# A change to a kernel

A Trainium2 kernel in Tile. Each change is traced through the code before it is run; then its result is given, and at the end why.

## The inputs

From the reference program:

~~~python
D_MODEL = 1024
BATCH = 1
SEQ = 2048
DEPTH = 1
CHUNK = 64
HEAD_DIM = 64
D_RWKV = 512
D_ATT = 512
D_MIX = D_RWKV + D_ATT
N_RWKV_HEADS = D_RWKV // HEAD_DIM
N_ATT_HEADS = D_ATT // HEAD_DIM
LORA_W = 64
LORA_A = 64
N_LEFT_CHUNKS = 8
BAND = (N_LEFT_CHUNKS + 1) * CHUNK
REL_CLIP = 128
N_REL = CHUNK + REL_CLIP
RMS_EPS = 1e-6
GN_EPS = 64e-5
D_SHIFT = 4 * D_RWKV + LORA_W + LORA_A
D_IN = D_SHIFT + 4 * D_ATT
kernel_name = 'hybrid_rwkv7_chunkattn_adaln_trunk'
_drawn_inputs = setup_inputs
def setup_inputs(seed: int = 0) -> dict:
    key = jax.random.key(seed)
    ks = jax.random.split(key, 22)
    n = lambda i, shape: jax.random.normal(ks[i], shape, jnp.float32)
    L = DEPTH
    return {
        'x': n(0, (BATCH, SEQ, D_MODEL)),
        'c': n(1, (BATCH, D_MODEL)),
        'norm_g': 1.0 + 0.1 * n(2, (L, D_MODEL)),
        'w_ada': n(3, (L, D_MODEL, 3 * D_MODEL)) * (0.5 * D_MODEL ** -0.5),
        'b_ada': 0.02 * n(4, (L, 3 * D_MODEL)),
        'w_in': n(5, (L, D_MODEL, D_IN)) * (D_MODEL ** -0.5),
        'mu_shift': jax.random.uniform(ks[6], (L, D_SHIFT), jnp.float32),
        'w0': -1.0 + 0.5 * n(7, (L, D_RWKV)),
        'w2': n(8, (L, LORA_W, D_RWKV)) * (0.5 * LORA_W ** -0.5),
        'a0': 0.5 * n(9, (L, D_RWKV)),
        'a2': n(10, (L, LORA_A, D_RWKV)) * (0.5 * LORA_A ** -0.5),
        'k_k': 0.85 + 0.05 * n(11, (L, D_RWKV)),
        'k_a': 1.0 + 0.05 * n(12, (L, D_RWKV)),
        'r_k': 0.1 * n(13, (L, N_RWKV_HEADS, HEAD_DIM)),
        'lnx_g': 1.0 + 0.1 * n(14, (L, D_RWKV)),
        'lnx_b': 0.02 * n(15, (L, D_RWKV)),
        'q_norm_g': 1.0 + 0.1 * n(16, (L, HEAD_DIM)),
        'k_norm_g': 1.0 + 0.1 * n(17, (L, HEAD_DIM)),
        'rel_bias': 0.5 * n(18, (L, N_ATT_HEADS, N_REL)),
        'w_out': n(19, (L, D_MIX, D_MODEL)) * (D_MIX ** -0.5),
    }
def setup_inputs(seed=0):
    import zlib
    import numpy as np
    out = dict(_drawn_inputs(seed))
    spreads = {}
    factors = {'b_ada': 4.614,
     'w2': 5.488,
     'k_k': 40.344,
     'k_a': 7.012,
     'lnx_g': 5.127,
     'lnx_b': 27.27,
     'q_norm_g': 8.0,
     'k_norm_g': 8.0,
     'rel_bias': 8.0}
    for name, (base, spread) in spreads.items():
        noise = np.random.default_rng([zlib.crc32(name.encode()), seed]).standard_normal(out[name].shape)
        drawn = base * np.exp(spread * noise) if base else spread * noise
        out[name] = jnp.asarray(drawn.astype(out[name].dtype))
    for name, factor in factors.items():
        out[name] = (out[name] * factor).astype(out[name].dtype)
    return out
~~~

## The kernel

This version passes the check below. Parts that the changes do not touch are left out, as marked.

~~~python
import math
from contextlib import ExitStack, nullcontext
import numpy as np
import concourse.bass as bass
import concourse.tile as tile
from concourse import mybir
F32 = mybir.dt.float32
F32R = mybir.dt.float32r
BF16 = mybir.dt.bfloat16
AF = mybir.ActivationFunctionType
ALU = mybir.AluOpType
AX = mybir.AxisListType
PSUM = bass.MemoryType.PSUM
DRAM = bass.MemoryType.DRAM
P = 128
TCARGS = dict(schedule_with_timeline_sim=True)
S = 2048
D = 1024
KT = D // P
NP = 4
TA = 512
TR = 256
NCB = TR // 64
C0 = math.exp(-0.5)
BIG = 1e30
SC = {}
# ... lines 27 to 31 left out
NSC = _o
F0, F1, NPRE = 0, 0.95, 1
CS = {}
# ... lines 35 to 38 left out
NCS = _o
NCP = CS["ma"][0]
# ... lines 41 to 54 left out
def body(tc, nc, x, xT, wi, wadaT, wo, sc, cst, bx, w2, a2, cb, eyes, outT):
    ctx = ExitStack()
    with ctx:
        pool = lambda name, st=ctx, **k: st.enter_context(tc.tile_pool(name=name, **k))
# ... lines 59 to 62 left out
        y_d = dp.tile([NP, P, S], F32, name="y_d")
        ar_d = dp.tile([NP, P, 2 * S], F32, name="ar_d")
        kb_d = dp.tile([NP, P, 2 * S], F32, name="kb_d")
        bv_d = dp.tile([NP, P, S], F32, name="bv_d")
        v_d = dp.tile([NP, P, S], F32, name="v_d")
        sg_d = dp.tile([NP, P, S], F32, name="sg_d")
        sct = cp.tile([P, NSC], F32, name="sct")
        nc.sync.dma_start(out=sct, in_=sc)
        cs = cp.tile([P, NCP], F32, name="cs")
# ... lines 72 to 74 left out
        C = lambda n: cs[:, CS[n][0]:CS[n][1]]
        ident = C("ident")
        dv = cp.tile([P, 44], F32, name="dv")
        _d = [0]
        def derived(w):
            o = _d[0]
            _d[0] += w
            return dv[:, o:o + w]
        nhalf = cp.tile([P, 16], F32, name="nhalf")
        nc.gpsimd.memset(nhalf, -0.5)
        def sub(eng, out, full, hi):
            eng.tensor_tensor(out=out, in0=full, in1=hi.bitcast(F32), op=ALU.subtract)
        def split_half(src, q):
            raw = wx.tile([P, 512], F32, name="raw", tag="raw", bufs=3)
            nc.sync.dma_start(out=raw, in_=src[:, q * 512:(q + 1) * 512])
            hi = wx.tile([P, 512], F32R, name="whi", tag="whi", bufs=3)
            nc.scalar.copy(out=hi, in_=raw)
            lo = wx.tile([P, 512], F32R, name="wlo", tag="wlo", bufs=3)
            sub(nc.gpsimd, lo, raw, hi)
            return hi, lo
        def gemm_k(ps, w, h, k, kw, first, last):
            (wh, wl), (hh, hl) = w, h
            f = slice(kw * P, kw * P + P)
            nc.tensor.matmul(ps, lhsT=wh[:, f], rhs=hh[:, k, :], start=first, stop=False)
            nc.tensor.matmul(ps, lhsT=wh[:, f], rhs=hl[:, k, :], start=False, stop=False)
            nc.tensor.matmul(ps, lhsT=wl[:, f], rhs=hh[:, k, :], start=False, stop=last)
        def gemm(ps, src, h):
            ws = [split_half(src, q) for q in range(2)]
            for k in range(KT):
                gemm_k(ps, ws[k // 4], h, k, k % 4, k == 0, k == KT - 1)
        modv = cp.tile([P, 24], F32, name="modv")
        wcall = cp.tile([P, NP, S // 64], F32, name="wcall")
        def mod_part(wp, sil, ms):
            for m in ms:
                w = wp.tile([P, D], F32, name="wada", bufs=7)
                nc.sync.dma_start(out=w, in_=wadaT[m])
                nc.vector.tensor_tensor_reduce(out=w, in0=w, in1=sil, scale=1.0, scalar=0.0, op0=ALU.mult, op1=ALU.add,
                                               accum_out=modv[:, m:m + 1])
                nc.vector.tensor_tensor(out=modv[:, m:m + 1], in0=modv[:, m:m + 1], in1=col("bada", m), op=ALU.add)
# ... lines 114 to 116 left out
def q_setup(tc, nc, e):
    eyes, pool, dp, C, ar_d, kb_d, y_d = (e[k] for k in ("eyes", "pool", "dp", "C", "ar_d", "kb_d", "y_d"))
    wo, xT, outT, psp, modv, split_half, gemm_k, sub = (e[k] for k in ("wo", "xT", "outT", "psp", "modv", "split_half", "gemm_k", "sub"))
    xa_d = dp.tile([KT, P, S], F32, name="xa_d")
    rq = pool("rq", e["ctx"], bufs=1, side="right")
    NB = S // TR
    l_d = dp.tile([NB, NCB * 2 * 8, 32, 32], F32, name="l_d")
    xt_d = dp.tile([NB, NCB * 2 * 8, 32, 32], F32, name="xt_d")
    blk_st = {}
    pace = [None]
    def load2(name, src, b):
        o = rq.tile([P, NP, NCB, 2, 64], F32, name=name, bufs=2)
        nc.sync.dma_start(out=o.rearrange("p k a b c -> p k (a b c)"),
                          in_=src[:, :, 2 * b * TR:2 * (b + 1) * TR].rearrange("k p t -> p k t"))
        return o
    def diag(b, q, blk):
        o = 64 - 64 * q + 32 * blk
        return blk_st[b]["g"][o:o + 32, :, q::2, 64 + 32 * blk:96 + 32 * blk]
    def dview(d, b, q, blk):
        return d[b].rearrange("(c k h q) s t -> k q s c h t", c=NCB, k=2, q=2)[blk, q]
    def prefetch(b):
        blk_st[b] = dict(ar=load2("ar", ar_d, b), kb=load2("kb", kb_d, b))
    def qmat(b, psa):
# ... lines 140 to 142 left out
        ar, kb = s_["ar"], s_["kb"]
        g = rq.tile([P, NCB, 8, P], F32, name="g", bufs=2)
# ... lines 145 to 158 left out
    def inv(b):
        lt = rq.tile([P, 32, 32], F32, name="lt", bufs=1)
        xt = rq.tile([P, 16, 32], F32, name="xtt", bufs=1)
# ... lines 162 to 167 left out
        pd = rq.tile([P, 512], F32, name="pd", bufs=1)
# ... lines 169 to 182 left out
    def y_att(b):
        yh = rq.tile([P, 4, 512], F32R, name="yh", bufs=1)
        yl = rq.tile([P, 4, 512], F32R, name="yl", bufs=1)
        for k in range(4):
            r = rq.tile([P, 512], F32, name="yraw", bufs=2)
            nc.sync.dma_start(out=r, in_=y_d[k, :, b * 512:b * 512 + 512])
            nc.scalar.copy(out=yh[:, k, :], in_=r)
            sub(nc.gpsimd, yl[:, k, :], r, yh[:, k, :])
        return yh, yl
    def output(b, half, y=None, t0=0, n=512):
# ... lines 193 to 197 left out
        for m in range(KT):
            w = split_half(wo[m], half)
            xt = rq.tile([P, 512], F32, name="xres", bufs=3)[:, 0:n]
            nc.sync.dma_start(out=xt, in_=src[m, :, tsl])
            ps = psp.tile([P, 512], F32, name="ps_out", tag="pj")[:, 0:n]
            for k in range(4):
                with (tc.issue_after(pace[0].ins) if pace[0] is not None else nullcontext()):
                    gemm_k(ps, w, (yh, yl), k, k, k == 0, k == 3)
                if k == 1:
                    yield
            nc.vector.scalar_tensor_tensor(out=xt, in0=ps, scalar=modv[:, 16 + m:17 + m], in1=xt, op0=ALU.mult, op1=ALU.add)
            nc.gpsimd.dma_start(out=dst[m, :, tsl], in_=xt)
            yield
    return dict(st=blk_st, qmat=qmat, inv=inv, output=output, pace=pace)
def seq(*gs):
    for g in gs:
        yield from g
def run(*items):
    N = 60
    done = [0] * len(items)
    for i in range(1, N + 1):
        for j, (g, n, f0, f1) in enumerate(items):
            want = int(n * min(1.0, max(0.0, (i / N - f0) / (f1 - f0))) + 1e-6)
            while done[j] < want:
                next(g, None)
                done[j] += 1
def drain(g):
    for _ in g:
        pass
def phase_a(tc, nc, e):
    x, xT, wi, bx, cst, cb, w2, a2 = (e[k] for k in ("x", "xT", "wi", "bx", "cst", "cb", "w2", "a2"))
    C, col, cols, ident, derived = (e[k] for k in ("C", "col", "cols", "ident", "derived"))
    g1, modv, wcall, nhalf, psp, wx, pool = (e[k] for k in ("g1", "modv", "wcall", "nhalf", "psp", "wx", "pool"))
    y_d, ar_d, kb_d, bv_d, v_d, sg_d = (e[k] for k in ("y_d", "ar_d", "kb_d", "bv_d", "v_d", "sg_d"))
    gemm, mod_part, sub = (e[k] for k in ("gemm", "mod_part", "sub"))
    st = ExitStack()
    with st:
# ... lines 235 to 239 left out
        def W(name):
            return ap.tile([P, 520], F32, name=name, tag="w", bufs=10)[:, 0:512]
        def pst(name):
            return ps_t.tile([P, 512], F32, name=name, tag="pt")
        def psm(name):
            return pst(name)
        def TT(o, i0, i1, eng=nc.vector):
            eng.tensor_tensor(out=o, in0=i0, in1=i1, op=ALU.mult)
        def TS(eng, o, i, a, b):
            eng.tensor_scalar(out=o, in0=i, scalar1=a, scalar2=b, op0=ALU.mult, op1=ALU.add)
        c8 = lambda t: t.rearrange("p (c t) -> p c t", t=64)
        def bcast_t(name, rb):
            pr = pst(name)
            for i in range(4):
                nc.tensor.transpose(pr[:, i * P:(i + 1) * P], rb[:, i * P:(i + 1) * P], ident)
            return pr
        def load_x(b):
            ss = ap.tile([P, 8], F32, name="ss", bufs=2)
            for i in range(8):
                xt = ap.tile([P, 512], F32, name="xt", tag="xt", bufs=2)
                nc.sync.dma_start(out=xt, in_=x[4 * b + i // 2, :, (i % 2) * 512:(i % 2) * 512 + 512])
                nc.scalar.activation(xt, xt, AF.Square, accum_out=ss[:, i:i + 1])
            s4 = ap.tile([P, 4], F32, name="s4", bufs=2)
            nc.vector.tensor_tensor(out=s4, in0=ss[:, 0::2], in1=ss[:, 1::2], op=ALU.add)
            nc.vector.tensor_scalar(out=s4, in0=s4, scalar1=1.0 / D, scalar2=1e-6, op0=ALU.mult, op1=ALU.add)
            r4 = ap.tile([P, 4], F32, name="r4", bufs=2)
            nc.gpsimd.tensor_tensor(out=r4, in0=s4, in1=nhalf[:, 0:4], op=ALU.pow)
            rb = W("rbx")
            nc.scalar.copy(out=rb.rearrange("p (a b) -> p a b", b=P), in_=r4.unsqueeze(2).broadcast_to([P, 4, P]))
            return rb
        def finish_x(rb):
            pr = bcast_t("ps_rx", rb)
            rsb = W("rsb")
            nc.scalar.copy(out=rsb, in_=pr)
            return rsb
        def build_k(b, k, rsb, h):
            hh, hl = h
            t = W("hx")
            nc.sync.dma_start(out=t, in_=xT[k, :, b * TA:b * TA + TA])
            nc.vector.scalar_tensor_tensor(out=t, in0=t, scalar=g1[:, k:k + 1], in1=rsb, op0=ALU.mult, op1=ALU.mult)
            nc.scalar.activation(hh[:, k, :], t, AF.Identity, bias=modv[:, k:k + 1])
            nc.vector.scalar_tensor_tensor(out=hl[:, k, :], in0=t, scalar=modv[:, k:k + 1], in1=hh[:, k, :].bitcast(F32),
                                           op0=ALU.add, op1=ALU.subtract)
        def h_tiles():
            return (ap.tile([P, KT, 512], F32R, name="hh"), ap.tile([P, KT, 512], F32R, name="hl"))
        def build_h(b, rb):
            rsb = finish_x(rb)
            h = h_tiles()
            for k in range(KT):
                build_k(b, k, rsb, h)
            return h
        mst = ExitStack()
        mp = pool("mp", mst, bufs=1, side="right")
        sil = mp.tile([P, D], F32, name="sil")
        nc.sync.dma_start(out=sil, in_=cb)
        sth = mp.tile([P, D], F32, name="sth", tag="wada", bufs=7)
        nc.scalar.activation(sth, sil, AF.Tanh, scale=0.5)
        nc.vector.tensor_scalar(out=sth, in0=sth, scalar1=0.5, scalar2=0.5, op0=ALU.mult, op1=ALU.add)
        nc.vector.tensor_tensor(out=sil, in0=sth, in1=sil, op=ALU.mult)
        rsb = finish_x(load_x(0))
        h0 = h_tiles()
        for k in range(KT):
            mod_part(mp, sil, (8 + k, k))
            nc.vector.scalar_tensor_tensor(out=g1[:, k:k + 1], in0=modv[:, 8 + k:9 + k], scalar=1.0, in1=col("ng", k),
                                           op0=ALU.add, op1=ALU.mult)
            build_k(0, k, rsb, h0)
        mod_part(mp, sil, range(16, 24))
        mst.close()
        aq = pool("aq", ast, bufs=1, side="right")
        kc = aq.tile([P, NP, 2, 1024], F32R, name="kc")
        vc = aq.tile([P, 8, 8, P], F32R, name="vc")
        zero = W("zero")[:, 0:P]
        nc.gpsimd.memset(zero, 0.0)
        pth = aq.tile([P, 6, 256], F32R, name="pth")
        ptl = aq.tile([P, 6, 256], F32R, name="ptl")
        for t in (pth, ptl):
            nc.vector.tensor_copy(out=t[:, 0, P:256], in_=zero)
            nc.vector.tensor_copy(out=t[:, 5, 0:P], in_=zero)
        carry = ap.tile([P, 17], F32, name="carry")
        nc.gpsimd.memset(carry, 0.0)
        omu, hw0, ha0, ka5, ka1, qg8 = derived(17), derived(4), derived(4), derived(4), derived(4), derived(1)
        TS(nc.vector, omu, cols("mu"), -1.0, 1.0)
# ... lines 322 to 327 left out
        for src in (w2, a2):
# ... lines 329 to 331 left out
            hi, lo = (ap.tile([P, 512], F32R, name=f"lw{len(lws)}{i}") for i in range(2))
            nc.scalar.copy(out=hi, in_=lw)
            sub(nc.vector, lo, lw, hi)
            lws.append((hi, lo))
        def lora_mm(ps, q, p):
            for i in range(2):
                nc.tensor.matmul(ps, lhsT=lws[q][i][:, p * P:(p + 1) * P], rhs=lor[0][q], start=(i == 0), stop=(i == 1))
        bones = ap.tile([P, P], F32R, name="bonesr")
        bo = W("bo")[:, 0:P]
        nc.sync.dma_start(out=bo, in_=cst[:, CS["bones"][0]:CS["bones"][1]])
        nc.vector.tensor_copy(out=bones, in_=bo)
        mab = aq.tile([P, 640], F32, name="mab")
        nc.sync.dma_start(out=mab, in_=cst[:, NCP:NCP + 640])
        ma, mb = mab[:, 0:384], mab[:, 384:640]
        def head_sums(sq, name, n):
            sm = psm(name)
            for i in range(4):
                nc.tensor.matmul(sm[:, n + 2 * i:n + 2 * i + 2], lhsT=sq[:, i * P:(i + 1) * P], rhs=C("bo2"), start=True, stop=True)
            return sm
        def WR(name):
            return ap.tile([P, 520], F32R, name=name, tag="w", bufs=10)[:, 0:512]
        def proj(b, p, h, hold):
            kcol = slice((b % 2) * TA, (b % 2) * TA + TA)
            qk, sqs = [], []
            ms = ap.tile([P, 16], F32, name="ms", bufs=2)
            def sums(j):
                sm = head_sums(sqs[j], "ps_sm", 0)
                nc.vector.tensor_scalar(out=ms[:, 8 * j:8 * j + 8], in0=sm[:, 0:8], scalar1=1.0 / 64, scalar2=1e-6,
                                        op0=ALU.mult, op1=ALU.add)
            for j, base in ((0, 17), (1, 21)):
                ps = psp.tile([P, 512], F32, name="ps_qk", tag="pj")
# ... lines 363 to 366 left out
                nc.scalar.activation(sq, ps, AF.Square)
                sqs.append(sq)
                sb = W("qkraw")
                nc.scalar.activation(sb, ps, AF.Identity, scale=(qg8 if j == 0 else cols("kg")))
                qk.append(sb)
                yield
            ps = psp.tile([P, 512], F32, name="ps_v", tag="pj")
            gemm(ps, wi[25 + p], h)
            sums(1)
            vt = W("vt")
            nc.scalar.copy(out=vt, in_=ps)
            rq = ap.tile([P, 16], F32, name="rq", bufs=2)
            nc.gpsimd.tensor_tensor(out=rq, in0=ms, in1=nhalf, op=ALU.pow)
            rbs = []
            for j in range(2):
                rb = W("rb")
                nc.scalar.copy(out=c8(rb), in_=rq[:, 8 * j:8 * j + 8].unsqueeze(2).broadcast_to([P, 8, 64]))
                rbs.append(rb)
            yield
            ps = psp.tile([P, 512], F32, name="ps_g", tag="pj")
# ... lines 387 to 389 left out
            sg = aq.tile([P, TA], F32, name="sg", bufs=2)
            nc.vector.scalar_tensor_tensor(out=sg, in0=th, scalar=1.0, in1=ps, op0=ALU.add, op1=ALU.mult)
            pv = psm("ps_vt")
            for i in range(4):
                nc.tensor.transpose(pv[:, i * P:(i + 1) * P], vt[:, i * P:(i + 1) * P], ident)
            v0 = 4 * (b % 2)
            pv = pv.rearrange("p (a f) -> p a f", f=P)
            for h2 in range(2):
                hi = vc[:, v0:v0 + 4, 2 * p + h2, 64 * h2:64 * h2 + 64]
                nc.scalar.copy(out=hi, in_=pv[:, :, 64 * h2:64 * h2 + 64])
                sub(nc.vector, vc[:, v0:v0 + 4, 2 * p + h2, 64 - 64 * h2:128 - 64 * h2], pv[:, :, 64 * h2:64 * h2 + 64], hi)
            qs = aq.tile([P, 2, 2, TA], F32R, name="qs", bufs=2)
            for j in range(2):
# ... lines 403 to 405 left out
                for hh_ in range(2):
                    o, t = slice(64 * hh_, 64 * hh_ + 64), slice(64 - 64 * hh_, 128 - 64 * hh_)
                    if j == 0:
                        nc.scalar.copy(out=qs[o, hh_, 0, :], in_=qn[o])
                        nc.scalar.copy(out=qs[t, hh_, 0, :], in_=qn[o])
                        sub(nc.gpsimd, qs[o, hh_, 1, :], qn[o], qs[o, hh_, 0, :])
                        sub(nc.vector, qs[t, hh_, 1, :], qn[o], qs[o, hh_, 0, :])
                    else:
                        nc.scalar.copy(out=kc[o, p, hh_, kcol], in_=qn[o])
                        sub(nc.vector, kc[t, p, hh_, kcol], qn[o], kc[o, p, hh_, kcol])
            nb = aq.tile([P, 2, 256], F32, name="nb", bufs=2)
            nc.sync.dma_start(out=nb, in_=bx[:, 2 * p:2 * p + 2, :])
            for h2 in range(2):
                nc.scalar.activation(nb[:, h2, :], nb[:, h2, :], AF.Identity, scale=-1.0, bias=col("rbc", 2 * p + h2))
            nc.gpsimd.tensor_tensor(out=nb, in0=nb, in1=mb.unsqueeze(1).broadcast_to([P, 2, 256]), op=ALU.add)
            hold.extend((qs, sg, nb))
            yield
        def attn(b, p, hold):
            qs, sg, nb = hold
            tsl = slice(b * TA, b * TA + TA)
            ya = W("ya")
            def score(out, hh_, i, k0, k1):
                while k0 < k1:
                    r0 = k0 % 8
                    n = min(k1 - k0, 8 - r0)
                    for a in range(2):
                        nc.tensor.matmul(out[:, 0:n * P], lhsT=qs[:, hh_, a, i * P:(i + 1) * P],
                                         rhs=kc[:, p, hh_, r0 * P:(r0 + n) * P], start=(a == 0), stop=(a == 1))
                    out = out[:, n * P:]
                    k0 += n
            for u in range(2):
                po = ps_o.tile([P, 2, 256], F32, name="ps_o", tag="o")
                ls = aq.tile([P, 4], F32, name="ls", bufs=2)
                j0 = 4 * b + 2 * u
                m0 = max(0, 4 - j0)
                for hh_ in range(2):
                    hd = 2 * p + hh_
                    for v in range(2):
# ... lines 444 to 446 left out
                        sp = aq.tile([P, 640], F32, name="sp", bufs=2)
                        mn = ap.tile([P, 2], F32, name="mn", bufs=4)
                        if na:
                            sa = ps_s.tile([P, 512], F32, name="ps_sa", tag="sa")
                            score(sa, hh_, i, ka, kb)
                        sbk = ps_s.tile([P, 512], F32, name="ps_sb", tag="sb")
                        score(sbk, hh_, i, kb, j + 1)
                        if na:
                            m_ap = ma[:, 0:na] if j >= 4 else ma[:, 64:64 + na]
                            nc.vector.tensor_tensor_reduce(out=sp[:, 0:na], in0=sa[:, 0:na], in1=m_ap, scale=1.0, scalar=3e38,
                                                           op0=ALU.add, op1=ALU.min, accum_out=mn[:, 0:1])
                        nc.vector.tensor_tensor_reduce(out=sp[:, na:na + nbk], in0=sbk[:, 0:nbk], in1=nb[:, hh_, 256 - nbk:256],
                                                       scale=1.0, scalar=(mn[:, 0:1] if na else 3e38),
                                                       op0=ALU.add, op1=ALU.min, accum_out=mn[:, 1:2])
                        n = na + nbk
                        nc.scalar.activation(sp[:, 0:n], sp[:, 0:n], AF.Exp, scale=-1.0, bias=mn[:, 1:2],
                                             accum_out=ls[:, 2 * v + hh_:2 * v + hh_ + 1])
                        nk = n // P
                        for lo in range(0, nk, 3):
                            hi = min(nk, lo + 3)
                            pp = pst("ps_pt").rearrange("p (a b) -> p a b", b=P)[:, 0:hi - lo, :]
                            for kk in range(lo, hi):
                                nc.tensor.transpose(pp[:, kk - lo, :], sp[:, kk * P:(kk + 1) * P], ident)
                            m1 = ka - j0 + 4 + lo
                            ph = pth[:, m1:m1 + hi - lo, v * P:(v + 1) * P]
                            nc.scalar.copy(out=ph, in_=pp)
                            sub(nc.vector, ptl[:, m1:m1 + hi - lo, v * P:(v + 1) * P], pp, ph)
                        yield
                    for m in range(m0, 6):
                        wv_ = vc[:, (j0 - 4 + m) % 8, hd, :]
                        nc.tensor.matmul(po[:, hh_, :], lhsT=wv_, rhs=pth[:, m, :], start=(m == m0), stop=False)
                        nc.tensor.matmul(po[:, hh_, :], lhsT=wv_, rhs=ptl[:, m, :], start=False, stop=(m == 5))
                rl = aq.tile([P, 4], F32, name="rl", bufs=2)
                nc.vector.reciprocal(rl, ls)
                rb = W("rbl")[:, 0:256]
                nc.scalar.copy(out=c8(rb), in_=rl.unsqueeze(2).broadcast_to([P, 4, 64]))
                yt = W("yt")[:, 0:256]
                nc.scalar.copy(out=yt[0:64], in_=po[64:128, 0, :])
                nc.scalar.copy(out=yt[64:128], in_=po[0:64, 1, :])
                yu = ya[:, 256 * u:256 * u + 256]
                for h2 in range(2):
                    hr = slice(64 * h2, 64 * h2 + 64)
                    nc.vector.tensor_tensor(out=yu[hr], in0=po[hr, h2, :], in1=yt[hr], op=ALU.add)
                pr = psm("ps_of")
                for v in range(2):
                    nc.tensor.transpose(pr[:, v * P:(v + 1) * P], rb[:, v * P:(v + 1) * P], ident)
                TT(yu, yu, pr[:, 0:256])
                nc.vector.scalar_tensor_tensor(out=yu, in0=yu, scalar=0.5, in1=sg[:, 256 * u:256 * u + 256], op0=ALU.mult, op1=ALU.mult)
            nc.sync.dma_start(out=y_d[p, :, tsl], in_=ya)
        def shift(b, ft, h, out):
            ps = psp.tile([P, 512], F32, name="ps_r", tag="pj")
            gemm(ps, wi[ft], h)
            mu = col("mu", ft)
            nc.scalar.activation(out, ps, AF.Identity, scale=omu[:, ft:ft + 1])
            nc.vector.scalar_tensor_tensor(out=out[:, 0:1], in0=carry[:, ft:ft + 1], scalar=mu, in1=out[:, 0:1],
                                           op0=ALU.mult, op1=ALU.add)
            nc.vector.scalar_tensor_tensor(out=out[:, 1:512], in0=ps[:, 0:511], scalar=mu, in1=out[:, 1:512],
                                           op0=ALU.mult, op1=ALU.add)
            nc.scalar.copy(out=carry[:, ft:ft + 1], in_=ps[:, 511:512])
        lor = [None]
        def rproj(b, p, h):
            tsl = slice(b * TA, b * TA + TA)
            tsl2 = slice(2 * b * TA, 2 * b * TA + 2 * TA)
            if p == 0:
                lo = W("lora")
                shift(b, 16, h, lo)
                nc.scalar.activation(lo[0:64], lo[0:64], AF.Tanh)
                lor[0] = [ap.tile([P, TA], F32R, name=f"lora{q}", bufs=1) for q in range(2)]
                for q in range(2):
                    hr = slice(64 * q, 64 * q + 64)
                    hi = lor[0][q][0:64]
                    nc.scalar.copy(out=hi, in_=lo[hr])
                    sub(nc.vector, lor[0][q][64:128], lo[hr], hi)
            yield
            k1 = W("k1")
# ... lines 522 to 529 left out
            ms = ap.tile([P, 8], F32, name="msk", bufs=2)
            nc.vector.tensor_scalar(out=ms, in0=sm[:, 0:8], scalar1=1e-24, scalar2=None, op0=ALU.max)
            rk_ = ap.tile([P, 8], F32, name="rkn", bufs=2)
            nc.gpsimd.tensor_tensor(out=rk_, in0=ms, in1=nhalf[:, 0:8], op=ALU.pow)
            rb = W("rbk")
            nc.scalar.copy(out=c8(rb), in_=rk_.unsqueeze(2).broadcast_to([P, 8, 64]))
            pl = pst("ps_l")
            lora_mm(pl, 0, p)
# ... lines 538 to 544 left out
            TS(nc.vector, sig, sig, 0.5, 0.5)
            nc.vector.tensor_tensor_scan(sig, C("scan"), sig, 0.0, ALU.mult, ALU.add)
            wt = ap.tile([P, 520], F32, name="wt", tag="w", bufs=10).rearrange("p (c t) -> p c t", t=65)
            nc.gpsimd.memset(wt[:, :, 0:1], 1.0)
            nc.scalar.activation(wt[:, :, 1:65], c8(sig), AF.Exp, scale=-C0)
            wv = W("wv")
            nc.scalar.activation(wv, sig, AF.Exp, scale=C0)
            nc.gpsimd.tensor_copy(out=wcall[:, p, 8 * b:8 * b + 8], in_=wt[:, :, 64])
            yield
            kf = W("kf")
            TS(nc.vector, kf, ta, ka5[:, p:p + 1], ka1[:, p:p + 1])
            TS(nc.vector, ta, ta, -0.5, -0.5)
            TT(kf, kf, k1, nc.gpsimd)
            ar = ap.tile([P, 8, 2, 64], F32, name="art", bufs=1)
            TT(ar[:, :, 0, :], c8(r1), wt[:, :, 1:65])
            nc.vector.scalar_tensor_tensor(out=r1, in0=r1, scalar=col("rk", p), in1=kf, op0=ALU.mult, op1=ALU.mult)
            rks = WR("rkh"), WR("rkl")
            nc.scalar.copy(out=rks[0], in_=r1)
            sub(nc.gpsimd, rks[1], r1, rks[0])
            yield
            v1 = W("v1")
# ... lines 566 to 569 left out
            kk = W("kkn")
            nc.vector.scalar_tensor_tensor(out=kk, in0=k1, scalar=col("kk", p), in1=pr, op0=ALU.mult, op1=ALU.mult)
            TT(ar[:, :, 1, :], c8(kk), wt[:, :, 0:64])
            nc.sync.dma_start(out=ar_d[p, :, tsl2], in_=ar.rearrange("p a b c -> p (a b c)"))
            TT(ta, ta, kk)
            kb = ap.tile([P, 8, 2, 64], F32, name="kbt", bufs=1)
            for q in range(2):
                hr = slice(64 * q, 64 * q + 64)
                TT(kb[hr, :, 1 - q, :], c8(ta)[hr], c8(wv)[hr])
                TT(kb[hr, :, q, :], c8(kf)[hr], c8(wv)[hr])
            nc.sync.dma_start(out=kb_d[p, :, tsl2], in_=kb.rearrange("p a b c -> p (a b c)"))
            yield
            gr = W("gr")
            shift(b, 12 + p, h, gr)
            yield
            pb = psm("ps_b")
            for i in range(2):
                nc.tensor.matmul(pb, lhsT=bones, rhs=rks[i], start=(i == 0), stop=(i == 1))
            bv = W("bv")
            TT(bv, pb, v1)
            nc.sync.dma_start(out=bv_d[p, :, tsl], in_=bv)
            th = W("thr")
            nc.scalar.activation(th, gr, AF.Tanh, scale=0.5)
            nc.vector.scalar_tensor_tensor(out=gr, in0=th, scalar=1.0, in1=gr, op0=ALU.add, op1=ALU.mult)
            nc.sync.dma_start(out=sg_d[p, :, tsl], in_=gr)
        prev = None
        nblk = S // TA
        for b in range(nblk):
            h = h0 if b == 0 else build_h(b, rb_next)
            for p in range(NP):
                hold = []
# ... lines 601 to 611 left out
                if prev is not None:
                    items.append((prev, 8, F0, F1))
                run(*items)
                for it in items[::-1]:
# ... lines 616 to 625 left out
            drain(g)
        att0 = q["output"](0, 1)
        for _ in range(6):
            next(att0)
        return q, att0
def phase_r(tc, nc, e, q_, att0):
    C, col, ident = (e[k] for k in ("C", "col", "ident"))
    nhalf, pool, wcall, sub = (e[k] for k in ("nhalf", "pool", "wcall", "sub"))
    bv_d, v_d, sg_d = (e[k] for k in ("bv_d", "v_d", "sg_d"))
    NB = S // TR
    st = ExitStack()
    with st:
        rp = pool("rp", st, bufs=1)
        ps_m = pool("ps_mr", st, bufs=2, space=PSUM)
        ps_y = pool("ps_y", st, bufs=1, space=PSUM)
        ps_u = pool("ps_u", st, bufs=2, space=PSUM)
        psm = lambda name: ps_m.tile([P, 512], F32, name=name, tag="m")
        blk_st, qmat, inv, output = q_["st"], q_["qmat"], q_["inv"], q_["output"]
        yrw = {}
        pace = q_["pace"]
        def load1(name, src, b, bufs):
            o = rp.tile([P, NP, TR], F32, name=name, bufs=bufs)
            nc.sync.dma_start(out=o, in_=src[:, :, b * TR:(b + 1) * TR].rearrange("k p t -> p k t"))
            return o
        def pre(n):
            b, c = divmod(n, NCB)
            s_ = blk_st[b]
            if c == 0:
                s_["gg"] = load1("gg", sg_d, b, 2)
                s_["bv"] = load1("bv", bv_d, b, 2)
                s_["vf"] = load1("vf", v_d, b, 2)
            pk = psm("ps_kt")
            for p in range(NP):
                nc.tensor.transpose(pk[:, p * P:(p + 1) * P], s_["kb"][:, p, c, :, :].rearrange("p a b -> p (a b)"), ident)
            kt = rp.tile([P, 8, 64], F32, name="kt", bufs=2)
            nc.scalar.copy(out=kt.rearrange("p a b -> p (a b)"), in_=pk)
            if c % 2 == 0:
                pv = psm("ps_vr")
                for p in range(NP):
                    nc.tensor.transpose(pv[:, p * P:(p + 1) * P], s_["vf"][:, p, c * 64:(c + 2) * 64], ident)
                pv = pv.rearrange("p (a b) -> p a b", b=64)
                uvs = []
                for d in range(2):
                    uv = rp.tile([P, 8, 64], F32, name="uv", bufs=4)
                    for q in range(2):
                        nc.scalar.copy(out=uv[64 * q:64 * q + 64, q::2, :], in_=pv[64 * d:64 * d + 64, q::2, :])
                    uvs.append(uv)
                s_["uv"] = uvs
            uv = s_["uv"][c % 2]
            yield
            g = s_["g"][:, c]
            x1 = rp.tile([P, 4, 32], F32, name="x1", bufs=1)
            t1 = rp.tile([P, 4, 32], F32, name="mg", bufs=1)
            pms = []
            for q in range(2):
                a = 64 - 64 * q
                nc.vector.transpose(out=x1[a:a + 32], in_=g[a:a + 32, q::2, 64:96])
            for q in range(2):
                a = 64 - 64 * q
                pm = ps_u.tile([P, 4, 32], F32, name=f"ps_mg{q}", tag="u")
                pms.append(pm)
                for i in range(4):
                    nc.tensor.matmul(pm[a + 32:a + 64, i, :], lhsT=g[a:a + 32, 2 * i + q, 96:128], rhs=x1[a:a + 32, i, :],
                                     start=(i == 0), stop=(i == 3))
                nc.scalar.copy(out=t1[a + 32:a + 64], in_=pm[a + 32:a + 64])
            yield
            for q in range(2):
                a = 64 - 64 * q
                for i in range(4):
                    nc.tensor.matmul(pms[q][a:a + 32, i, :], lhsT=t1[a + 32:a + 64, i, :], rhs=g[a + 32:a + 64, 2 * i + q, 96:128],
                                     start=(i == 0), stop=(i == 3))
                nc.scalar.copy(out=g[a:a + 32, q::2, 96:128], in_=pms[q][a:a + 32])
            s_[c] = (kt, uv)
        z0 = rp.tile([P, NP, 64], F32, name="z", tag="z", bufs=2)
        nc.gpsimd.memset(z0, 0.0)
        def chain(nchunk):
            z = z0
            ys = None
            pend = None
            yield from pre(0)
            for n in range(nchunk):
                b, c = divmod(n, NCB)
                s_ = blk_st[b]
                ar, g = s_["ar"], s_["g"][:, c]
                kt, uv = s_[c]
                pys = []
                pb = rp.tile([P, 4, 64], F32, name="pb", bufs=2)
                for q in range(2):
                    hr = slice(64 * q, 64 * q + 64)
                    ho = slice(64 - 64 * q, 128 - 64 * q)
                    py = ps_y.tile([P, NP, 64], F32, name=f"ps_py{q}", tag=f"y{q}")
                    pys.append(py)
                    for i in range(NP):
                        nc.tensor.matmul(py[ho, i, :], lhsT=g[hr, 2 * i + q, 64:128], rhs=uv[hr, 2 * i + q, :], start=(i == 0), stop=False)
                    for i in range(NP):
                        nc.tensor.matmul(py[ho, i, :], lhsT=ar[hr, i, c, 1, :], rhs=z[hr, i, :], start=False, stop=(i == 3))
                    if q == 0:
                        nc.scalar.copy(out=pb[ho], in_=py[ho])
                    else:
                        nc.vector.tensor_copy(out=pb[ho], in_=py[ho])
                yield
                nx = pre(n + 1) if n + 1 < nchunk else iter(())
                next(nx, None)
                yield
                for q in range(2):
                    ho = slice(64 - 64 * q, 128 - 64 * q)
                    pu = ps_u.tile([P, NP, 64], F32, name=f"ps_u{q}", tag="u")
                    for i in range(NP):
                        pace[0] = nc.tensor.matmul(pu[ho, i, :], lhsT=g[ho, 2 * i + q, 64:128], rhs=pb[ho, i, :], start=(i == 0), stop=(i == 3))
                    if q == 0:
                        nc.scalar.copy(out=uv[ho, q::2, :], in_=pu[ho])
                    else:
                        nc.vector.tensor_copy(out=uv[ho, q::2, :], in_=pu[ho])
                yield
                if pend is not None:
                    gn2(*pend)
                    pend = None
                yield
                pz = ps_u.tile([P, NP, 64], F32, name="ps_z", tag="u")
                for q in range(2):
                    hr = slice(64 * q, 64 * q + 64)
                    for i in range(NP):
                        pace[0] = nc.tensor.matmul(pz[hr, i, :], lhsT=kt[:, 2 * i + q, :], rhs=uv[:, 2 * i + q, :], start=(i == 0), stop=(i == 3))
                za = rp.tile([P, NP, 64], F32, name="za", bufs=1)
                nc.vector.tensor_tensor(out=za, in0=pz, in1=z, op=ALU.add)
                zn = rp.tile([P, NP, 64], F32, name="z", tag="z", bufs=2)
                nc.vector.tensor_tensor(out=zn, in0=za, in1=wcall[:, :, n].unsqueeze(2).broadcast_to([P, NP, 64]), op=ALU.mult)
                yield
                if c % 2 == 0:
                    ys = rp.tile([P, 8, 64], F32, name="ys", bufs=2)
                yr = slice(64 * (c % 2), 64 * (c % 2) + 64)
                for q in range(2):
                    hr = slice(64 * q, 64 * q + 64)
                    for i in range(NP):
                        nc.tensor.matmul(pys[q][hr, i, :], lhsT=ar[hr, i, c, 0, :], rhs=z[hr, i, :], start=(i == 0), stop=False)
                    for i in range(NP):
                        nc.tensor.matmul(pys[q][hr, i, :], lhsT=g[:, 2 * i + q, 0:64], rhs=uv[:, 2 * i + q, :],
                                         start=False, stop=(i == 3))
                    nc.scalar.copy(out=ys[yr, q::2, :], in_=pys[q][hr])
                z = zn
                next(nx, None)
                yield
                if c % 2 == 1:
                    rs = gn1(ys)
                    pend = (ys, rs, s_["gg"], s_["bv"], slice((c - 1) * 64, (c + 1) * 64), b * TR + (c - 1) * 64)
                next(nx, None)
                yield
            gn2(*pend)
        bc = lambda t: t.unsqueeze(2).broadcast_to([P, 8, 64])
        def gn1(ys):
            s1 = rp.tile([P, 8], F32, name="s1", bufs=2)
            nc.vector.tensor_reduce(out=s1, in_=ys, axis=AX.X, op=ALU.add)
            nc.vector.tensor_scalar(out=s1, in0=s1, scalar1=-1.0 / 64, scalar2=None, op0=ALU.mult)
            nc.gpsimd.tensor_tensor(out=ys, in0=ys, in1=bc(s1), op=ALU.add)
            ysq = rp.tile([P, 8, 64], F32, name="ysq", bufs=1)
            nc.scalar.activation(ysq, ys, AF.Square)
            s2 = rp.tile([P, 8], F32, name="s2", bufs=2)
            nc.vector.tensor_reduce(out=s2, in_=ysq, axis=AX.X, op=ALU.add)
            nc.vector.tensor_scalar(out=s2, in0=s2, scalar1=1.0 / 64, scalar2=64e-5, op0=ALU.mult, op1=ALU.add)
            rs = rp.tile([P, 8], F32, name="rsg", bufs=2)
            nc.gpsimd.tensor_tensor(out=rs, in0=s2, in1=nhalf[:, 0:8], op=ALU.pow)
            return rs
        def gn2(ys, rs, gg, bv, cc, ts0):
            nc.vector.tensor_tensor(out=ys, in0=ys, in1=bc(rs), op=ALU.mult)
            pf = psm("ps_yf")
            for p in range(NP):
                nc.tensor.transpose(pf[:, p * P:(p + 1) * P], ys[:, 2 * p:2 * p + 2, :].rearrange("p a b -> p (a b)"), ident)
            yf = rp.tile([P, NP, P], F32, name="yf", bufs=2)
            for p in range(NP):
                nc.scalar.activation(yf[:, p, :], pf[:, p * P:(p + 1) * P], AF.Identity, scale=col("lg", p), bias=col("lb", p))
            nc.vector.tensor_tensor(out=yf, in0=yf, in1=bv[:, :, cc], op=ALU.add)
            nc.vector.scalar_tensor_tensor(out=yf, in0=yf, scalar=0.5, in1=gg[:, :, cc], op0=ALU.mult, op1=ALU.mult)
            b, t0 = divmod(ts0, 512)
            if t0 == 0:
                yrw[b] = (rp.tile([P, 4, 512], F32R, name="yrh", bufs=2), rp.tile([P, 4, 512], F32R, name="yrl", bufs=2))
            yh, yl = (t[:, :, t0:t0 + P] for t in yrw[b])
            nc.scalar.copy(out=yh, in_=yf)
            sub(nc.gpsimd, yl, yf, yh)
        rw = lambda b, t0=0, n=512: output(b, 0, yrw[b], t0, n)
        def filler():
            for b, half in ((1, 1), (2, 1), (0, 0), (3, 1), (1, 0), (2, 0)):
                yield from (output(b, 1) if half else rw(b))
            yield from rw(3, 0, 256)
        fill = seq(att0, filler())
        ch = chain(S // 64)
        next(ch)
        next(ch)
        for b in range(NB):
            items = [(ch, 28, 0, 1), (fill, 14 if b < NB - 1 else 30, 0, 1)]
            if b + 1 < NB:
                items += [(qmat(b + 1, psm), 9, 0, 0.15), (inv(b + 1), 13, 0.15, 0.5)]
            run(*items)
            for g in items[2:]:
                drain(g[0])
        drain(fill)
        drain(ch)
        drain(rw(3, 256, 256))
_OUT = (KT, P, S)
def layout(a):
    f = {k: np.ascontiguousarray(np.asarray(v)) for k, v in a.items()}
    fm = lambda v: v.reshape(-1, P).T
    x = f["x"][0]
    wt = lambda w: w.reshape(KT, P, -1, P).transpose(2, 1, 0, 3).reshape(-1, P, D)
    rb = f["rel_bias"][0]
    dup = lambda v: np.concatenate([v, v])[:, None]
    parts = {
        "ng": fm(f["norm_g"][0]), "bada": fm(f["b_ada"][0]), "mu": fm(f["mu_shift"][0]), "w0": fm(f["w0"][0]),
        "a0": fm(f["a0"][0]), "kk": fm(f["k_k"][0]), "ka": fm(f["k_a"][0]), "rk": fm(f["r_k"][0].reshape(-1)),
        "lg": fm(f["lnx_g"][0]), "lb": fm(f["lnx_b"][0]), "qg": dup(f["q_norm_g"][0]), "kg": dup(f["k_norm_g"][0]),
        "rbc": np.broadcast_to(rb[:, 191], (P, 8)),
    }
    dist = 128 + np.arange(P)[:, None] - np.arange(256)[None, :]
    idx = np.clip(dist, -63, 128) + 63
    return {
        "x": x.reshape(16, P, D), "xT": x.T.reshape(KT, P, S), "wi": wt(f["w_in"][0]), "wadaT": f["w_ada"][0].T.reshape(24, P, D),
        "wo": wt(f["w_out"][0]), "sc": np.concatenate([parts[n] for n in SC], axis=1), "cst": consts(),
        "cb": np.broadcast_to(f["c"][0], (P, D)), "bx": rb[:, idx].transpose(1, 0, 2), "w2": f["w2"][0], "a2": f["a2"][0],
        "eyes": np.repeat(np.eye(32, dtype=np.float32).reshape(16, 2, 32).transpose(1, 0, 2).reshape(2, 512), 64, axis=0),
    }
def kernel(**inputs):
    import concourse.bacc as bacc
    from concourse.bass_utils import run_bass_kernel_spmd as run
    nc = bacc.Bacc("TRN2", target_bir_lowering=False, num_devices=1)
    arrays, args = {}, {}
    for n, v in layout(inputs).items():
        v = np.ascontiguousarray(v)
        arrays["in_" + n] = v
        args[n] = nc.dram_tensor("in_" + n, v.shape, mybir.dt.from_np(v.dtype), kind="ExternalInput").ap()
    args["outT"] = nc.dram_tensor("out_0", _OUT, F32, kind="ExternalOutput").ap()
# ... lines 855 to 860 left out
~~~

## The check

Each version is built for the chip and then run in the instruction-level simulator with its race detector on. The run must end, and the outputs must be finite and agree with the reference within bounds. A version can fail by a data race, a semaphore race, a deadlock, NaN or inf, wrong values, a read of memory that it has not written, or a refusal by the build. The simulator fills memory that was never written with NaN and refuses most reads of bytes that still belong to an earlier tile. Tile gives a tile its slot at its first write; tiles of one tag take their slots in the order in which the code first writes them, while other ready work may be reordered; a deadlock over slots is found when the kernel is built.

## Change 1, to the kernel above

~~~diff
--- before.py
+++ after.py
@@ -668,6 +668,7 @@
                 for d in range(2):
                     uv = rp.tile([P, 8, 64], F32, name="uv", bufs=4)
                     for q in range(2):
+                        nc.gpsimd.memset(uv[64 - 64 * q:128 - 64 * q, q::2, :], 0.0)
                         nc.scalar.copy(out=uv[64 * q:64 * q + 64, q::2, :], in_=pv[64 * d:64 * d + 64, q::2, :])
                     uvs.append(uv)
                 s_["uv"] = uvs
@@ -698,6 +699,10 @@
             s_[c] = (kt, uv)
         z0 = rp.tile([P, NP, 64], F32, name="z", tag="z", bufs=2)
         nc.gpsimd.memset(z0, 0.0)
+        zbd = [rp.tile([P, NP, 2, 64], F32, name=f"zbd{i}") for i in range(2)]
+        zero = rp.tile([P, 512], BF16, name="zero")
+        for t in zbd + [zero]:
+            nc.gpsimd.memset(t, 0.0)
         def chain(nchunk):
             z = z0
             ys = None
@@ -708,21 +713,15 @@
                 s_ = blk_st[b]
                 ar, g = s_["ar"], s_["g"][:, c]
                 kt, uv = s_[c]
-                pys = []
                 pb = rp.tile([P, 4, 64], F32, name="pb", bufs=2)
-                for q in range(2):
-                    hr = slice(64 * q, 64 * q + 64)
-                    ho = slice(64 - 64 * q, 128 - 64 * q)
-                    py = ps_y.tile([P, NP, 64], F32, name=f"ps_py{q}", tag=f"y{q}")
-                    pys.append(py)
-                    for i in range(NP):
-                        nc.tensor.matmul(py[ho, i, :], lhsT=g[hr, 2 * i + q, 64:128], rhs=uv[hr, 2 * i + q, :], start=(i == 0), stop=False)
-                    for i in range(NP):
-                        nc.tensor.matmul(py[ho, i, :], lhsT=ar[hr, i, c, 1, :], rhs=z[hr, i, :], start=False, stop=(i == 3))
-                    if q == 0:
-                        nc.scalar.copy(out=pb[ho], in_=py[ho])
-                    else:
-                        nc.vector.tensor_copy(out=pb[ho], in_=py[ho])
+                py = ps_y.tile([P, NP, 2, 64], F32, name="ps_py", tag="y", bufs=2)
+                nc.tensor.matmul(py.rearrange("p a b c -> p (a b c)"), lhsT=zero[:, 0:P], rhs=zero, start=True, stop=False)
+                for h in range(8):
+                    nc.tensor.matmul(py[64:128, h // 2, h % 2, :], lhsT=g[:, h, 64:128], rhs=uv[:, h, :], start=False, stop=False)
+                for i in range(NP):
+                    nc.tensor.matmul(py[:, i], lhsT=ar[:, i, c].rearrange("p a b -> p (a b)"), rhs=zbd[n % 2][:, i], start=False, stop=(i == 3))
+                nc.scalar.copy(out=pb[64:128], in_=py[64:128, :, 0, :])
+                nc.vector.tensor_copy(out=pb[0:64], in_=py[64:128, :, 1, :])
                 yield
                 nx = pre(n + 1) if n + 1 < nchunk else iter(())
                 next(nx, None)
@@ -749,19 +748,20 @@
                 za = rp.tile([P, NP, 64], F32, name="za", bufs=1)
                 nc.vector.tensor_tensor(out=za, in0=pz, in1=z, op=ALU.add)
                 zn = rp.tile([P, NP, 64], F32, name="z", tag="z", bufs=2)
-                nc.vector.tensor_tensor(out=zn, in0=za, in1=wcall[:, :, n].unsqueeze(2).broadcast_to([P, NP, 64]), op=ALU.mult)
+                wb = wcall[:, :, n].unsqueeze(2).broadcast_to([P, NP, 64])
+                for q in range(2):
+                    hr = slice(64 * q, 64 * q + 64)
+                    nc.vector.tensor_tensor(out=zbd[(n + 1) % 2][hr, :, q, :], in0=za[hr], in1=wb[hr], op=ALU.mult)
+                nc.gpsimd.tensor_tensor(out=zn, in0=za, in1=wb, op=ALU.mult)
                 yield
                 if c % 2 == 0:
                     ys = rp.tile([P, 8, 64], F32, name="ys", bufs=2)
                 yr = slice(64 * (c % 2), 64 * (c % 2) + 64)
-                for q in range(2):
-                    hr = slice(64 * q, 64 * q + 64)
-                    for i in range(NP):
-                        nc.tensor.matmul(pys[q][hr, i, :], lhsT=ar[hr, i, c, 0, :], rhs=z[hr, i, :], start=(i == 0), stop=False)
-                    for i in range(NP):
-                        nc.tensor.matmul(pys[q][hr, i, :], lhsT=g[:, 2 * i + q, 0:64], rhs=uv[:, 2 * i + q, :],
-                                         start=False, stop=(i == 3))
-                    nc.scalar.copy(out=ys[yr, q::2, :], in_=pys[q][hr])
+                pf = psm("ps_f")[0:64].rearrange("p (a b) -> p a b", b=64)
+                for h in range(8):
+                    nc.tensor.matmul(pf[:, h, :], lhsT=g[:, h, 0:64], rhs=uv[:, h, :], start=(h == 0), stop=(h == 7))
+                nc.scalar.copy(out=ys[yr], in_=py[0:64].rearrange("p a b c -> p (a b) c"))
+                nc.vector.tensor_tensor(out=ys[yr], in0=pf, in1=ys[yr], op=ALU.add)
                 z = zn
                 next(nx, None)
                 yield
@@ -777,7 +777,7 @@
             nc.vector.tensor_reduce(out=s1, in_=ys, axis=AX.X, op=ALU.add)
             nc.vector.tensor_scalar(out=s1, in0=s1, scalar1=-1.0 / 64, scalar2=None, op0=ALU.mult)
             nc.gpsimd.tensor_tensor(out=ys, in0=ys, in1=bc(s1), op=ALU.add)
-            ysq = rp.tile([P, 8, 64], F32, name="ysq", bufs=1)
+            ysq = rp.tile([P, 8, 64], F32, name="ysq", tag="yf", bufs=2)
             nc.scalar.activation(ysq, ys, AF.Square)
             s2 = rp.tile([P, 8], F32, name="s2", bufs=2)
             nc.vector.tensor_reduce(out=s2, in_=ysq, axis=AX.X, op=ALU.add)
@@ -790,7 +790,7 @@
             pf = psm("ps_yf")
             for p in range(NP):
                 nc.tensor.transpose(pf[:, p * P:(p + 1) * P], ys[:, 2 * p:2 * p + 2, :].rearrange("p a b -> p (a b)"), ident)
-            yf = rp.tile([P, NP, P], F32, name="yf", bufs=2)
+            yf = rp.tile([P, NP, P], F32, name="yf", tag="yf", bufs=2)
             for p in range(NP):
                 nc.scalar.activation(yf[:, p, :], pf[:, p * P:(p + 1) * P], AF.Identity, scale=col("lg", p), bias=col("lb", p))
             nc.vector.tensor_tensor(out=yf, in0=yf, in1=bv[:, :, cc], op=ALU.add)
~~~

### Trace

1. The diff, hunk by hunk.
- Hunk 1, `pre`: a GpSimd memset zeroes `uv[64-64q:128-64q, q::2, :]`, the half that the copy does not write. Tag `uv`, bufs=4.
- Hunk 2: new SBUF tiles `zbd0`, `zbd1` ([128,4,2,64] fp32) and `zero` ([128,512] bf16), all memset to 0.
- Hunk 3: tags `y0`, `y1` give way to one tile `py` [128,4,2,64], tag `y`, bufs=2. One zero matmul opens it, then 8 `g` matmuls at K=128 and 4 `ar` matmuls against `zbd[n % 2]`. Two copies fill `pb`.
- Hunk 4: VectorE writes `zbd[(n+1) % 2]` and GpSimd writes `zn`. The `g[:, h, 0:64]` matmuls go to a new tile `ps_f` (tag `m`), and `ys` is built by a copy and an add.
- Hunks 5 and 6: `ysq` and `yf` share tag `yf`, bufs=2.

2. `uv` writers. For q=0 the copy writes partitions 0:64 of heads 0,2,4,6 and the memset writes 64:128 of them. For q=1 the halves are mirrored. All 128×8×64 elements are written before the first read at K=128. The target is SBUF, which GpSimd may write. The later write `uv[ho, q::2, :]` is tracked by Tile against the memset and against the reads in hunk 3.

3. Are the new `g` reads written? `lhsT=g[:, h, 64:128]` reads all 128 partitions. The old code read `g[hr, 2i+q, 64:128]` at the same place and `g[ho, 2i+q, 64:128]` one step later for `pu`. The only printed writer, `nc.scalar.copy(out=g[a:a+32, q::2, 96:128], ...)`, ends `pre`. For n=0, `yield from pre(0)` finishes first. For n+1, three `next(nx, None)` calls run the three segments of `pre` inside trip n, so the copy precedes trip n+1. The `ho` half is therefore in the state that `pu` used, and finite. It meets the zeros of step 2, so the product equals the old K=64 product. The other writers lie in `qmat` and `inv`, which are left out.

4. PSUM size. `py` is 4×2×64×4 = 2048 bytes, one bank. Two buffers take 2 banks, as `y0` and `y1` did at one padded bank each. `ps_f` uses the existing two `m` slots.

5. Accumulation in `py`. The Trainium skill, page "PSUM — Partial Sum Buffer", states that a first matmul clears the written-bits of its bank on the quadrants it writes and sets them on its columns. It warns that a second such matmul in the same bank and quadrant breaks an open group.
- The zero matmul has M=128, N=512 and `start=True`, so it writes 0.0 and sets every bit. Both operands are bf16.
- All 12 later matmuls have `start=False` and add. No second start falls in this bank.
- Every one contracts over 128 partitions from partition 0, so no two row tiles share the bank. The 8 `g` outputs start at partition 64 with M=64.

6. Values in `py`. `ar[:, i, c]` flattens to [128,128], with columns 0:64 = slot 0 (r) and 64:128 = slot 1 (kk).
- `zbd[:, i]` holds z on partitions `hr` at index q and zero elsewhere.
- Output rows 0:64, index q, are `ar[hr,i,c,0].T @ z[hr,i]`. Rows 64:128 are `ar[hr,i,c,1].T @ z[hr,i]`, added to the `g` product at `[h//2, h%2]` = (i, q).
- The old code filled `pb[ho]`: q=0 went to 64:128 and q=1 to 0:64. The new copies put index 0 into `pb[64:128]` and index 1 into `pb[0:64]`, the same placement.
- The VectorE copy moves partitions 64:128 to 0:64 with one PSUM input and aligned starts. ScalarE and VectorE read the same bank and quadrants, and Tile serialises two engines on one bank of one tile.

7. `zbd` parity.
- n=0 reads `zbd0` (all zero, equal to `z0`) and writes `zbd1`. n=1 reads `zbd1` and writes `zbd0`.
- n=16 reads `zbd0`, written at n=15. n=31 reads `zbd1` and writes `zbd0`, which is left unread.
- The off-diagonal blocks are written only by the memset and stay zero.
- `za[hr]` and `wb[hr]` start on the same partition, so the two-quadrant VectorE hang does not apply.
- `zn` on GpSimd has only SBUF operands, and the broadcast input steps within the partition. `za` (bufs=1) is released after three readers that wait on nothing later.

8. `ys`.
- `pf` is [64,8,64], 512 columns. `start=(h == 0)` clears bits on quadrants 0 and 1, and heads 1 to 7 find clear bits on disjoint columns and overwrite. `uv` is read after its `ho` half was filled from `pu`.
- The copy takes `py[0:64]` as (a b) = 2i+q, which matches the old `q::2` order.
- For odd c the add has `in0=pf` on partitions 0:64 and `in1=ys[64:128]`. The Trainium skill, page "VectorE: DVE Perf Modes", limits both the hang and the build refusal to SBUF inputs with differing starts. Here one input is in PSUM and one in SBUF, so neither condition is met. Only one PSUM input is used.

9. Slot cycles, tag `y`. The tile `py` of trip n is released by the `ys` copy of trip n, so trip n+1 takes the other slot. Trip n+2 comes after that release in program order.

10. Slot cycles, tag `m`, two slots.
- The order in a trip is `ps_kt`, `ps_vr` (even next chunk), `ps_yf`, `ps_f`. Each has its readers written before the next yield.
- `ps_f` is read by the add directly after it, and the add needs only the copy of `py`.
- `qmat` also takes `psm` between yields. Its holding pattern is left out, but `ps_f` needs only one free slot, like `ps_kt` and `ps_yf`.

11. Tag `yf`. Both tiles are 2048 bytes. The order is `ysq` (trip 1), `yf` (trip 2), `ysq` (trip 3), and so on. `ysq` ends at its reduce and `yf` at `sub(nc.gpsimd, yl, yf, yh)`. That line waits for a `yrl` slot, freed by `rw(b-2)` in `fill`, which depends on no later `ysq`. Only slack changes.

12. SBUF. Added: 2048+2048+1024 = 5120 bytes. Removed: the 2048 of `ysq`. The net growth is 3072 bytes per partition. The total cannot be formed from the printed lines.

13. Weighing. No printed line gives a race, an unwritten read, a wrong index or a slot cycle. The riskiest new access is the K=128 read `g[:, h, 64:128]` against `uv[:, h, :]`. It is closed by the memset of `uv[64 - 64 * q:128 - 64 * q, q::2, :]` and by the completion of `pre` before the trip. The remaining exposure is a build refusal, over the 3072 bytes or the mixed-partition add. The forecast is a pass.

Verdict before the run: it passes the check (chance of passing: 70 in 100).

### Result

The version passed the check.

## Why change 1 passed

A near version failed with a data race:

~~~text
PsumBankConflict: PSUM bank conflict (core 0): PE WRITE(ps_py_12316) and the earlier PE WRITE(ps_py_12316) both use PSUM bank 4, partitions 0-31, and nothing orders them: the earlier instruction is PE instruction #5646 and engine PE is only synchronized with PE instructions through #5634. PSUM collision: two Tensor Engine matmuls from different row tiles (stationary operands at SBUF partitions 0 and 64, tiling mode 64x128) write the same PSUM bank quadrant (partitions 0-127 and 0-127) without ordering. The PE array runs different row tiles of one tiling mode concurrently; on trn2 this is NRT error 1004 (PSUM_COLLISION) at 4 or more fp32 columns per matmul and silently wrong sums at 1-2 colum [cut]
~~~

From that version to this one:

~~~diff
--- before.py
+++ after.py
@@ -669,4 +669,5 @@
                     uv = rp.tile([P, 8, 64], F32, name="uv", bufs=4)
                     for q in range(2):
+                        nc.gpsimd.memset(uv[64 - 64 * q:128 - 64 * q, q::2, :], 0.0)
                         nc.scalar.copy(out=uv[64 * q:64 * q + 64, q::2, :], in_=pv[64 * d:64 * d + 64, q::2, :])
                     uvs.append(uv)
@@ -700,5 +701,6 @@
         nc.gpsimd.memset(z0, 0.0)
         zbd = [rp.tile([P, NP, 2, 64], F32, name=f"zbd{i}") for i in range(2)]
-        for t in zbd:
+        zero = rp.tile([P, 512], BF16, name="zero")
+        for t in zbd + [zero]:
             nc.gpsimd.memset(t, 0.0)
         def chain(nchunk):
@@ -714,8 +716,7 @@
                 pb = rp.tile([P, 4, 64], F32, name="pb", bufs=2)
                 py = ps_y.tile([P, NP, 2, 64], F32, name="ps_py", tag="y", bufs=2)
-                for q in range(2):
-                    hr = slice(64 * q, 64 * q + 64)
-                    for i in range(NP):
-                        nc.tensor.matmul(py[:, i, q, :], lhsT=g[hr, 2 * i + q, :], rhs=uv[hr, 2 * i + q, :], start=(i + q == 0), stop=False)
+                nc.tensor.matmul(py.rearrange("p a b c -> p (a b c)"), lhsT=zero[:, 0:P], rhs=zero, start=True, stop=False)
+                for h in range(8):
+                    nc.tensor.matmul(py[64:128, h // 2, h % 2, :], lhsT=g[:, h, 64:128], rhs=uv[:, h, :], start=False, stop=False)
                 for i in range(NP):
                     nc.tensor.matmul(py[:, i], lhsT=ar[:, i, c].rearrange("p a b -> p (a b)"), rhs=zbd[n % 2][:, i], start=False, stop=(i == 3))
@@ -757,10 +758,9 @@
                     ys = rp.tile([P, 8, 64], F32, name="ys", bufs=2)
                 yr = slice(64 * (c % 2), 64 * (c % 2) + 64)
-                for q in range(2):
-                    ho = slice(64 - 64 * q, 128 - 64 * q)
-                    for i in range(NP):
-                        nc.tensor.matmul(py[0:64, i, q, :], lhsT=g[ho, 2 * i + q, 0:64], rhs=uv[ho, 2 * i + q, :],
-                                         start=False, stop=(i + q == 4))
+                pf = psm("ps_f")[0:64].rearrange("p (a b) -> p a b", b=64)
+                for h in range(8):
+                    nc.tensor.matmul(pf[:, h, :], lhsT=g[:, h, 0:64], rhs=uv[:, h, :], start=(h == 0), stop=(h == 7))
                 nc.scalar.copy(out=ys[yr], in_=py[0:64].rearrange("p a b c -> p (a b) c"))
+                nc.vector.tensor_tensor(out=ys[yr], in0=pf, in1=ys[yr], op=ALU.add)
                 z = zn
                 next(nx, None)
~~~

The weak place is merging the `y0` and `y1` tiles into one bank, `py` (4×2×64×4 = 2048 bytes). The rule is in the message and in the Trainium skill, "PSUM — Partial Sum Buffer": matmuls from different row tiles of one tiling mode must not write one bank and quadrant unordered. The original kernel also used `lhsT=g[hr, ...]`, but each `q` had its own PSUM tile.

The near version wrote `py[:, i, q, :]` from `lhsT=g[hr, 2 * i + q, :]`: K=64, stationary at partition 0 for q=0 and 64 for q=1, output on all 128 partitions. This fits the message (tiling mode 64x128, partitions 0-127 twice); no other matmul into `py` has K=64 with 128 output partitions, so the pair is one q=0 and one q=1 matmul of this loop. The message does not settle which of them is #5646. Its later `g[ho, 2 * i + q, 0:64]` loop into `py[0:64]` also mixes row tiles; whether it would be flagged is not run.

This version uses `lhsT=g[:, h, 64:128], rhs=uv[:, h, :]`. All 13 matmuls into `py` and the 8 into `ps_f` contract over 128 partitions, one row tile. The memset of `uv[64 - 64 * q:128 - 64 * q, q::2, :]` makes the added half contribute zero in the 8 `g` matmuls into `py`; by the time of the `ps_f` matmuls that half has been filled from `pu`, and both halves count. The `zero` matmul with `start=True` writes 0.0 and sets the written-bits on all four quadrants, so the 12 later ones add. A chip run: not run.

The trace in hindsight. Step 5 decided it: every matmul into `py` contracts over 128 partitions from partition 0, which is what the near version lacked. Steps 2 and 3 supplied the zeros that make this exact. Step 13 ranked the `g`/`uv` read as riskiest; the near run points to the shared bank.



Steps 3, 10 and 11 rested partly on left-out lines (`qmat`, `inv`, `output`), and step 12 could not form the SBUF total. The result settles both open doubts for the build and simulator: the 3072 extra bytes per partition fit, and the add of `pf` with `ys[64:128]` is accepted.

To carry over. When two PSUM tiles are merged into one bank, list for each matmul into it the start partition and K of `lhsT` and the output quadrants; unordered matmuls from different row tiles of one tiling mode on a shared quadrant collide. Where K is widened to 128 instead, check that the added half of an operand is written with zeros before the read and that the opening matmul covers every quadrant later accumulated into.
